# A change to a kernel

A Trainium2 kernel in Tile. Each change is traced through the code before it is run; then its result is given, and at the end why.

## The inputs

From the reference program:

~~~python
D_MODEL = 2048
BATCH = 1
SEQ = 512
DEPTH = 1
BRANCH_WIDTH = 1024
N_BRANCH = 3
A_HEADS = 8
A_KV_HEADS = 2
A_HEAD_DIM = 128
A_WIDTH = A_HEADS * A_HEAD_DIM
IDX_HEADS = 16
IDX_DIM = 64
TOPK_MAX = 256
IDX_SCALE = (IDX_DIM ** -0.5) * (IDX_HEADS ** -0.5)
A_SCALE = A_HEAD_DIM ** -0.5
B_HEADS = 8
B_Q_RANK = 512
B_KV_RANK = 256
B_NOPE = 128
B_ROPE = 64
B_QK_DIM = B_NOPE + B_ROPE
B_V = 128
B_WIDTH = B_HEADS * B_V
B_SCALE = B_QK_DIM ** -0.5
ROPE_THETA = 10000.0
N_MEM = 256
C_HEADS = 4
C_HEAD_DIM = 256
C_WIDTH = C_HEADS * C_HEAD_DIM
C_SCALE = C_HEAD_DIM ** -0.5
REL_BUCKETS = 32
REL_MAX_DIST = 128
Q_BLOCK = 128
EPS = 1e-6
IN_SIZES = (
    A_WIDTH,
    A_KV_HEADS * A_HEAD_DIM,
    A_KV_HEADS * A_HEAD_DIM,
    A_WIDTH,
    IDX_HEADS * IDX_DIM,
    IDX_DIM,
    IDX_HEADS,
    B_Q_RANK,
    B_KV_RANK,
    B_ROPE,
    B_WIDTH,
    C_WIDTH,
    C_WIDTH,
    N_BRANCH * D_MODEL,
)
IN_WIDTH = int(sum(IN_SIZES))
_drawn_inputs = setup_inputs
def setup_inputs(seed: int = 0) -> dict:
    key = jax.random.key(seed)
    ks = jax.random.split(key, 24)
    f32 = jnp.float32
    def nrm(k, shape, fan_in):
        return jax.random.normal(k, shape, f32) * (fan_in ** -0.5)
    def gain(k, shape):
        return 1.0 + 0.02 * jax.random.normal(k, shape, f32)
    x = jax.random.normal(ks[0], (BATCH, SEQ, D_MODEL), f32)
    mem = jax.random.normal(ks[1], (BATCH, N_MEM, D_MODEL), f32)
    positions = jnp.broadcast_to(jnp.arange(SEQ, dtype=jnp.int32)[None, :], (BATCH, SEQ))
    rel_bias = 0.5 * jax.random.normal(ks[2], (REL_BUCKETS, A_HEADS), f32)
    return {
        "x": x,
        "mem": mem,
        "positions": positions,
        "rel_bias": rel_bias,
        "norm_g": gain(ks[3], (DEPTH, D_MODEL)),
        "mem_norm_g": gain(ks[4], (DEPTH, D_MODEL)),
        "w_in": nrm(ks[5], (DEPTH, D_MODEL, IN_WIDTH), D_MODEL),
        "a_q_norm_g": gain(ks[6], (DEPTH, A_HEAD_DIM)),
        "a_k_norm_g": gain(ks[7], (DEPTH, A_HEAD_DIM)),
        "b_q_lat_norm_g": gain(ks[8], (DEPTH, B_Q_RANK)),
        "b_kv_lat_norm_g": gain(ks[9], (DEPTH, B_KV_RANK)),
        "w_b_uq": nrm(ks[10], (DEPTH, B_Q_RANK, B_HEADS * B_QK_DIM), B_Q_RANK),
        "w_b_ukv": nrm(ks[11], (DEPTH, B_KV_RANK, B_HEADS * (B_NOPE + B_V)), B_KV_RANK),
        "b_q_norm_g": gain(ks[12], (DEPTH, B_QK_DIM)),
        "b_k_norm_g": gain(ks[13], (DEPTH, B_QK_DIM)),
        "w_mem_kv": nrm(ks[14], (DEPTH, D_MODEL, 2 * C_WIDTH), D_MODEL),
        "c_q_norm_g": gain(ks[15], (DEPTH, C_HEAD_DIM)),
        "c_k_norm_g": gain(ks[16], (DEPTH, C_HEAD_DIM)),
        "w_branch": nrm(ks[17], (DEPTH, N_BRANCH, BRANCH_WIDTH, D_MODEL), BRANCH_WIDTH),
        "w_out": nrm(ks[18], (DEPTH, D_MODEL, D_MODEL), D_MODEL),
    }
def setup_inputs(seed=0):
    import zlib
    import numpy as np
    out = dict(_drawn_inputs(seed))
    spreads = {}
    factors = {'norm_g': 8.0,
     'mem_norm_g': 8.0,
     'a_q_norm_g': 8.0,
     'a_k_norm_g': 8.0,
     'b_q_lat_norm_g': 8.0,
     'b_kv_lat_norm_g': 8.0,
     'b_q_norm_g': 8.0,
     'b_k_norm_g': 8.0,
     'c_q_norm_g': 8.0,
     'c_k_norm_g': 8.0}
    for name, (base, spread) in spreads.items():
        noise = np.random.default_rng([zlib.crc32(name.encode()), seed]).standard_normal(out[name].shape)
        drawn = base * np.exp(spread * noise) if base else spread * noise
        out[name] = __import__('jax').numpy.asarray(drawn.astype(out[name].dtype))
    for name, factor in factors.items():
        out[name] = (out[name] * factor).astype(out[name].dtype)
    return out
~~~

## The kernel

This version passes the check below. Parts that the changes do not touch are left out, as marked.

~~~python
import math
from contextlib import ExitStack, contextmanager
import numpy as np
import concourse.bass as bass
import concourse.tile as tile
from concourse import mybir
from concourse._compat import with_exitstack
F32 = mybir.dt.float32
F32R = mybir.dt.float32r
BF = mybir.dt.bfloat16
I32 = mybir.dt.int32
AF = mybir.ActivationFunctionType
OP = mybir.AluOpType
AX = mybir.AxisListType
PSUM = bass.MemoryType.PSUM
DRAM = bass.MemoryType.DRAM
P = 128
T = 512
NT = T // P
D = 2048
KT = D // P
NM = 256
EPS = 1e-6
NEG = -1e30
LOW = -3.0e38
TOPK = 128
AQ, AK, AV, AZ, IQ, IK, IW = 0, 1024, 1280, 1536, 2560, 3584, 3648
BCQ, BCKV, BKPE, BZ = 3664, 4176, 4432, 4496
CQ, CZ, GA = 5520, 6544, 7568
IN_W = 13712
IDX_SCALE = (64 ** -0.5) * (16 ** -0.5)
A_SCALE = 128 ** -0.5
B_SCALE = 192 ** -0.5
C_SCALE = 256 ** -0.5
BUCKET_START = [LOW] + list(range(1, 17)) + [
    math.ceil(16 * 8.0 ** ((b - 16) / 16)) for b in range(17, 32)]
def constants():
    c = np.zeros((P, 33), np.float32)
    c[:, 0] = np.tile(np.asarray(BUCKET_START, np.float32), 4)
    c[:, 1:33] = (10000.0 ** (-np.arange(0, 64, 2) / 64)).astype(np.float32)[None]
    return c
PE = object()
EST = {}
STALL = []
class Engine:
    def __init__(self, plan, eng, kind):
        self._plan, self._eng, self._kind = plan, eng, kind
    def __getattr__(self, name):
        f = getattr(self._eng, name)
        if name == "dma_start":
            q = "q_" + self._kind
            return lambda *a, **k: self._plan.call(f, q, name, a, k)
        if self._kind == "pool":
            return f
        return lambda *a, **k: self._plan.call(f, self._kind, name, a, k)
class Plan:
    def __init__(self):
        self.clock = dict(pe=0.0, act=0.0, dve=0.0, dma=0.0)
        self.wrote, self.read = {}, {}
    @staticmethod
    def _aps(a, k):
        return [x for x in list(a) + list(k.values()) if isinstance(x, bass.AP)]
# ... lines 63 to 126 left out
    def done(name, book, but=None):
        return max((t for k, t in book.get(name, {}).items() if k != but), default=0.0)
    def ready(self, waits, slack, slack_pe):
        t = max([x.next_free() if isinstance(x, Ring) else self.done(x.tensor.name, self.wrote)
                 for x in waits if x is not PE], default=0.0)
        return t + (slack_pe if any(x is PE or isinstance(x, Ring) for x in waits) else slack)
class Slots:
    def __init__(self, plan, pool):
        self.plan, self.pool, self.past = plan, pool, {}
    def free(self, tag, n):
        past = self.past.get(tag, ())
        if len(past) < n:
            return 0.0
        return max(self.plan.done(past[-n], self.plan.read), self.plan.done(past[-n], self.plan.wrote))
    def tile(self, shape, dt, name, tag=None, bufs=1):
        tag = tag or name
        t = self.pool.tile(shape, dt, name=name, tag=tag, bufs=bufs)
        self.plan.read[t.tensor.name] = {"slot": self.free(tag, bufs)}
        self.past.setdefault(tag, []).append(t.tensor.name)
        return t
class Ring(Slots):
    def __init__(self, plan, pool, name, n, hold=False):
        super().__init__(plan, pool)
        self.name, self.n, self.hold, self.held = name, n, hold, set()
    def next_free(self):
        past = self.past.get(self.name, ())
        if len(past) >= self.n and past[-self.n] in self.held:
            return math.inf
        return self.free(self.name, self.n)
    def bank(self, shape):
        t = self.tile(shape, F32, self.name, self.name, self.n)
        if self.hold:
            self.held.add(t.tensor.name)
        return t
    def release(self, t):
        self.held.discard(t.tensor.name)
class Core:
    def __init__(self, nc, plan):
        self._nc = nc
        self.tensor = Engine(plan, nc.tensor, "pe")
        self.vector = Engine(plan, nc.vector, "dve")
        self.scalar = Engine(plan, nc.scalar, "act")
        self.gpsimd = Engine(plan, nc.gpsimd, "pool")
        self.sync = Engine(plan, nc.sync, "sync")
    def __getattr__(self, name):
        return getattr(self._nc, name)
def bc(ap, shape, axis):
    return ap.unsqueeze(axis).to_broadcast(shape)
FL = {}
class Flags(set):
    def __init__(self, plan):
        self.plan = plan
    def add(self, x):
        set.add(self, x)
        FL.setdefault(x, round(self.plan.clock["pe"] / 1e3, 1))
class Kern:
    LOOK = 4
    LOOK2 = 4
    Q0 = 1
    NRAW = 3
    def __init__(self, ctx, tc, A, out, dbg=None):
        self.plan = Plan()
        self.ctx, self.tc, self.nc, self.A, self.out = ctx, tc, Core(tc.nc, self.plan), A, out
        self.dbg = dbg or {}
    @contextmanager
    def slots(self, name, **k):
        with self.tc.tile_pool(name=name, bufs=1, **k) as p:
            yield Slots(self.plan, p)
    def rsqrt(self, pool, y, v, n):
        nc = self.nc
        t = pool.tile([P, n], F32, name="rs_t", tag="rs_t%d" % n, bufs=2)
        ii = pool.tile([P, n], I32, name="rs_i", tag="rs_i%d" % n, bufs=2)
        nc.vector.tensor_scalar(ii, v.bitcast(I32), 1, None, op0=OP.logical_shift_right)
        nc.vector.tensor_scalar(y.bitcast(I32), ii, -1.0, float(0x5F3759DF), op0=OP.mult, op1=OP.add)
        for _ in range(3):
            nc.vector.tensor_tensor(t, y, y, op=OP.mult)
            nc.vector.scalar_tensor_tensor(t, t, -0.5, v, op0=OP.mult, op1=OP.mult)
            nc.vector.scalar_tensor_tensor(y, t, 1.5, y, op0=OP.add, op1=OP.mult)
    def split(self, hi, lo, src, gain=None):
        nc = self.nc
        if gain is None:
            nc.scalar.activation(hi, src, AF.Copy)
            nc.vector.tensor_tensor(lo, src, hi, op=OP.subtract)
        else:
            nc.scalar.activation(hi, src, AF.Copy, scale=gain)
            nc.vector.scalar_tensor_tensor(lo, src, gain, hi, op0=OP.mult, op1=OP.subtract)
    def chunk(self, w, nk, cols, act, mode, nb, evac, need=None):
        self.chunks.append(dict(w=w, nk=nk, cols=cols, act=act, mode=mode, nb=nb, evac=evac, need=need))
    def stream(self):
        nc = self.nc
        mm = nc.tensor.matmul
        units, loads, lidx = [], [], {}
        for ci, c in enumerate(self.chunks):
            for k in range(c["nk"]):
                if k % 2 == 0:
                    loads.append((ci, k))
                lidx[ci, k] = len(loads) - 1
                units.append((ci, k))
        raw, hl = {}, {}
        nload = nsplit = 0
        def load_upto(n):
            nonlocal nload
            while nload < min(n, len(loads)):
                ci, k = loads[nload]
                c = self.chunks[ci]
                r = self.wp.tile([P, 2, 512], F32, name="wraw", tag="wraw", bufs=self.NRAW)
                nc.sync.dma_start(r[:, :, :c["cols"]],
                                  c["w"][k * P:(k + 2) * P, :].rearrange("(k p) c -> p k c", p=P))
                raw[nload] = r
                nload += 1
        def split_upto(n):
            nonlocal nsplit
            while nsplit < min(n, len(units)):
                ci, k = units[nsplit]
                j = lidx[ci, k]
                load_upto(j + self.NRAW)
                w = self.chunks[ci]["cols"]
                h = self.wp.tile([P, 512], F32R, name="whi", tag="whi", bufs=6)
                l = self.wp.tile([P, 512], F32R, name="wlo", tag="wlo", bufs=6)
                self.split(h[:, :w], l[:, :w], raw[j][:, k % 2, :w])
                hl[ci, k] = (h, l)
                nsplit += 1
# ... lines 249 to 252 left out
        for i, (ci, k) in enumerate(units):
            c = self.chunks[ci]
            split_upto(i + 1 + min(self.LOOK if c["nb"] == 4 else self.LOOK2, i))
            need = c["need"](k) if callable(c["need"]) else c["need"]
            while need and need not in self.flags:
                yield "stall"
            if k == 0:
                if c.get("pre"):
                    c["pre"]()
                c["ps"] = [self.pg.bank([P, 512]) for _ in range(c["nb"])]
            wh, wl = hl.pop((ci, k))
            ah, al = c["act"](k)
            s, e = k == 0, k == c["nk"] - 1
            for b in range(c["nb"]):
                p = c["ps"][b]
                if c["mode"] == "tm":
                    n = c["cols"]
                    sl = slice(b * P, (b + 1) * P)
                    mm(p[:, :n], ah[:, sl], wh[:, :n], start=s, stop=False)
                    mm(p[:, :n], ah[:, sl], wl[:, :n], start=False, stop=False)
                    mm(p[:, :n], al[:, sl], wh[:, :n], start=False, stop=e)
                else:
                    m = min(P, c["cols"] - b * P)
                    sl = slice(b * P, b * P + m)
                    mm(p[:m], wh[:, sl], ah, start=s, stop=False)
                    mm(p[:m], wh[:, sl], al, start=False, stop=False)
                    mm(p[:m], wl[:, sl], ah, start=False, stop=e)
                if not (e and b == c["nb"] - 1):
                    yield
            if e:
                c["evac"](c["ps"])
                yield
    SLACK = 0.0
    SLACK_PE = 1000.0
    GAP = 3
    BOOT = 4
    BACKLOG = 3000.0
    def defer(self, fs):
        for f in fs:
            self.later += [f] + [lambda: None] * (self.GAP - 1)
    def run(self, main, threads):
        live = [dict(gen=g, wait=()) for g in threads]
        def when(th):
            w = th["wait"]
            if isinstance(w, str):
                return 0.0 if w in self.flags else None
            return self.plan.ready(w or (), self.SLACK, self.SLACK_PE)
        def step(th):
            try:
                th["wait"] = next(th["gen"])
            except StopIteration:
                live.remove(th)
        def sweep():
            for th in list(live):
                for _ in range(4):
                    c = self.plan.clock
                    t = when(th)
                    if t is None or t > c["pe"] or max(c["dve"], c["act"]) > c["pe"] + self.BACKLOG:
                        break
                    step(th)
                    if th not in live or th["wait"] is None:
                        break
        def force():
            c = [(when(th), i) for i, th in enumerate(live) if when(th) not in (None, math.inf)]
            if self.later:
                self.later.pop(0)()
                return
            assert c, "deadlock"
            t, i = min(c)
            self.plan.clock["pe"] = max(self.plan.clock["pe"], t)
            step(live[i])
# ... lines 324 to 335 left out
    def setup(self):
        nc, A = self.nc, self.A
        cp = self.cp
        self.g_m = cp.tile([P, KT], F32, name="g_m")
        jp = cp.tile([P, P], I32, name="jp")
        nc.gpsimd.iota(jp, pattern=[[1, P]], base=0, channel_multiplier=-1)
        self.ident = cp.tile([P, P], F32, name="ident")
        warm = cp.tile([P, 1], F32, name="warm")
        nc.vector.memset(warm, 0.0)
        nc.scalar.activation(warm, warm, AF.Copy)
        nc.vector.tensor_scalar(self.ident, jp, 0.0, None, op0=OP.is_equal)
        self.identb = cp.tile([P, P], BF, name="identb")
        nc.vector.tensor_scalar(self.identb, jp, 0.0, None, op0=OP.is_equal)
        self.mneg = cp.tile([P, P], F32, name="mneg")
        nc.vector.tensor_scalar(self.mneg, jp, 0.0, NEG, op0=OP.is_gt, op1=OP.mult)
        self.mlow = cp.tile([P, P], F32, name="mlow")
        nc.vector.tensor_scalar(self.mlow, jp, 0.0, LOW, op0=OP.is_gt, op1=OP.mult)
        self.mnegb = cp.tile([P, P], BF, name="mnegb")
        nc.vector.tensor_copy(self.mnegb, self.mneg)
    def small_loads(self):
        nc, A, cp = self.nc, self.A, self.cp
        self.cst = cp.tile([P, 33], F32, name="cst")
        nc.gpsimd.dma_start(self.cst, A["consts"])
        def col(name, src, n):
            t = cp.tile([P, n], F32, name=name)
            nc.gpsimd.dma_start(t, src.rearrange("o (n p) -> p (o n)", p=P),)
            return t
# ... lines 363 to 371 left out
        self.g_bqr = cp.tile([P, 64], F32, name="g_bqr")
        nc.gpsimd.dma_start(self.g_bqr, A["b_q_norm_g"][:, P:].to_broadcast([P, 64]))
        self.g_bkr = cp.tile([P, 64], F32, name="g_bkr")
        nc.gpsimd.dma_start(self.g_bkr, A["b_k_norm_g"][:, P:].to_broadcast([P, 64]))
    def rotary_tables(self, pool):
        nc, A, cp = self.nc, self.A, self.cp
        pos = A["positions"]
        pi = pool.tile([P, NT], I32, name="pos_i")
        nc.gpsimd.dma_start(pi, pos.rearrange("o (n p) -> p (o n)", p=P))
        pf = pool.tile([P, NT], F32, name="pos_f")
        nc.vector.tensor_copy(pf, pi)
        n = NT * 32
        ang = pool.tile([P, NT, 32], F32, name="ang")
        nc.vector.tensor_tensor(ang, bc(pf, [P, NT, 32], 2), bc(self.cst[:, 1:33], [P, NT, 32], 1),
                                op=OP.mult)
        k = pool.tile([P, NT, 32], F32, name="rk")
        kh = pool.tile([P, NT, 32], F32, name="rkh")
        kl = pool.tile([P, NT, 32], F32, name="rkl")
        M = 12582912.0
# ... lines 391 to 393 left out
        nc.vector.tensor_tensor(kl, k, kh, op=OP.subtract)
        two_pi = 2 * math.pi
        c1 = float(np.float32(round(two_pi * 2 ** 9) / 2 ** 9))
# ... lines 397 to 404 left out
        self.sin = cp.tile([P, NT, 32], F32, name="sin")
        self.cos = cp.tile([P, NT, 32], F32, name="cos")
# ... lines 407 to 411 left out
    def sum_squares(self, pool, xs, dst):
        nc = self.nc
        junk = pool.tile([P, 1024], BF, name="junk", tag="junk")
        parts = pool.tile([P, 4], F32, name="parts", tag="parts", bufs=2)
        for i, x in enumerate(xs):
            nc.scalar.activation(junk[:, :x.shape[1]], x, AF.Square, accum_out=parts[:, i:i + 1])
        nc.vector.tensor_reduce(dst, parts[:, :len(xs)], axis=AX.X, op=OP.add)
# ... lines 419 to 422 left out
        def finish():
            k0, pt = prev
            ks = range(k0, k0 + per)
            ps = [pt[:, k - k0].rearrange("p a b -> p (a b)") for k in ks]
            for k, x in zip(ks, ps):
                nc.scalar.activation(hi[:, k], x, AF.Copy, scale=gain[:, k:k + 1])
            for k, x in zip(ks, ps):
                nc.vector.scalar_tensor_tensor(lo[:, k], x, gain[:, k:k + 1], hi[:, k], op0=OP.mult,
                                               op1=OP.subtract)
                self.flags.add("%s%d" % (name, k))
# ... lines 433 to 445 left out
    def mem_thread(self, pool, hi, lo):
# ... lines 447 to 451 left out
        ss = pool.tile([P, 2], F32, name="m_ss")
        v = pool.tile([P, 2], F32, name="m_v")
# ... lines 454 to 458 left out
    def x_thread(self, pool, hi, lo):
# ... lines 460 to 464 left out
        ss = pool.tile([P, NT], F32, name="x_ss")
        rs = pool.tile([P, NT], F32, name="x_rs")
        v = pool.tile([P, NT], F32, name="x_v")
        for t in range(NT):
            xs.append([])
            for q in range(2):
                x = pool.tile([P, 1024], F32, name="px", tag="px", bufs=8)
# ... lines 472 to 487 left out
    def spill_tile(self, key, nb, cols):
        t = self.dp.tile([P, nb, cols], F32, name="sp_" + key)
        self.sp[key] = t
        return t
    def to_dram(self, key, nb, cols, parts=P, scale=None):
        nc = self.nc
        dt = self.spill_tile(key, nb, cols)
        def evac(ps):
            for b in range(nb):
                st = self.wp.tile([P, 512], F32, name="stage", tag="stage", bufs=5)
                src, dst = ps[b][:parts, :cols], st[:parts, :cols]
                sc = 1.0 if scale is None else scale()[:, b:b + 1]
                if b % 2 == 0:
                    nc.scalar.activation(dst, src, AF.Copy, scale=sc)
                elif scale is None:
                    nc.vector.tensor_copy(dst, src)
                else:
                    nc.vector.tensor_scalar(dst, src, sc, None, op0=OP.mult)
                nc.gpsimd.dma_start(dt[:parts, b], dst)
            self.flags.add(key)
        return evac
    def tanh_to_dram(self, key):
        nc = self.nc
        dt = self.spill_tile(key, 4, 512)
        def evac(ps):
            for b in range(4):
                st = self.wp.tile([P, 512], F32, name="stage", tag="stage", bufs=5)
                nc.scalar.activation(st, ps[b], AF.Tanh, scale=0.5)
                nc.gpsimd.dma_start(dt[:, b], st)
            self.flags.add(key)
        return evac
    def latent_thread(self):
        nc = self.nc
        yield "bcq"
        for key, n, gain, (hi, lo) in (("bcq", 512, self.g_bl, self.cqT), ("bckv", 256, self.g_bk, self.ckT)):
            yield key
            raw = self.lp.tile([P, NT, 512], F32, name="lraw", tag="lraw", bufs=1)
            nc.gpsimd.dma_start(raw[:, :, :n], self.sp[key][:, :, :n])
            ss = self.lp.tile([P, NT], F32, name="l_ss", tag="l_ss")
            rs = self.lp.tile([P, NT], F32, name="l_rs", tag="l_rs")
            v = self.lp.tile([P, NT], F32, name="l_v", tag="l_v")
            yield [raw]
            junk = self.lp.tile([P, 512], BF, name="junk", tag="junk")
# ... lines 531 to 544 left out
    def kpe_thread(self):
# ... lines 546 to 548 left out
        raw = pool.tile([P, NT, 64], F32, name="kpe_raw")
        nc.gpsimd.dma_start(raw, self.sp["bckv"][:, :, 256:320])
        self.kpe_ss = pool.tile([P, NT], F32, name="kpe_ss")
        self.kpe = pool.tile([P, NT, 2, 64], F32, name="kpe")
        yield [raw]
        junk = pool.tile([P, 64], BF, name="junk64")
# ... lines 555 to 560 left out
    def rotate(self, pool, dst, src, g):
        nc = self.nc
        x = pool.tile([P, NT, 64], F32, name="ro_x", tag="ro_x")
        a = pool.tile([P, NT, 32], F32, name="ro_a", tag="ro_a")
        b = pool.tile([P, NT, 32], F32, name="ro_b", tag="ro_b")
# ... lines 566 to 573 left out
    def softmax(self, pool, pr, ps, scale, tag):
        nc = self.nc
        st = pool.tile([P, 4], F32, name=tag + "st", tag=tag + "st", bufs=2)
        nc.vector.tensor_reduce(st[:, 0:1], ps, axis=AX.X, op=OP.max, negate=True)
        nc.vector.tensor_tensor(st[:, 1:2], st[:, 0:1], scale, op=OP.mult)
        yield [st]
        nc.scalar.activation(pr, ps, AF.Exp, bias=st[:, 1:2], scale=scale, accum_out=st[:, 2:3])
        yield [st]
        nc.vector.reciprocal(st[:, 3:4], st[:, 2:3])
        nc.vector.tensor_scalar(pr, pr, st[:, 3:4], None, op0=OP.mult)
    def c_thread(self):
        nc = self.nc
        yield "bpool"
        with self.slots("cpool") as pool:
            def load(h):
                c, j = divmod(h, 2)
                sl = slice(j * 256, (j + 1) * 256)
                q = pool.tile([P, NT, 256], F32, name="c_q", tag="c_q")
                k = pool.tile([P, 2, 256], F32, name="c_k", tag="c_k")
                v = pool.tile([P, 2, 256], F32, name="c_v", tag="c_v")
                nc.gpsimd.dma_start(q, self.sp["cq%d" % c][:, :, sl])
                nc.gpsimd.dma_start(k, self.sp["ck%d" % c][:, :, sl])
                nc.gpsimd.dma_start(v, self.sp["cv%d" % c][:, :, sl])
                return q, k, v
            q, k, v = load(0)
            for h in range(4):
                c, j = divmod(h, 2)
                yield [q, k, v]
                ss = pool.tile([P, 6], F32, name="c_ss", tag="c_ss")
                rs = pool.tile([P, 6], F32, name="c_rs", tag="c_rs")
                vv = pool.tile([P, 6], F32, name="c_vv", tag="c_vv")
                junk = pool.tile([P, 256], BF, name="c_junk", tag="c_junk")
# ... lines 606 to 609 left out
                vh = pool.tile([P, 2, 256], F32R, name="c_vh", tag="c_vh")
                vl = pool.tile([P, 2, 256], F32R, name="c_vl", tag="c_vl")
                self.split(vh, vl, v)
                qh = pool.tile([P, 2, 512], F32R, name="c_qh", tag="c_qh")
                ql = pool.tile([P, 2, 512], F32R, name="c_ql", tag="c_ql")
                kh = pool.tile([P, 2, 256], F32R, name="c_kh", tag="c_kh")
                kl = pool.tile([P, 2, 256], F32R, name="c_kl", tag="c_kl")
# ... lines 617 to 639 left out
                for t2 in range(2):
                    pr = pool.tile([P, 2, 256], F32, name="c_pr", tag="c_pr")
                    ph = pool.tile([P, 2, 2, P], F32R, name="c_ph", tag="c_ph")
                    pl = pool.tile([P, 2, 2, P], F32R, name="c_pl", tag="c_pl")
# ... lines 644 to 677 left out
                    o = pool.tile([P, 2, 256], F32, name="c_o", tag="c_o", bufs=1)
# ... lines 679 to 682 left out
    def b_thread(self):
# ... lines 684 to 687 left out
        with self.slots("bpool") as pool:
            self.flags.add("bpool")
            def load(h):
                c, j = divmod(h, 2)
                q = pool.tile([P, NT, 192], F32, name="b_q", tag="b_q")
                kv = pool.tile([P, NT, 256], F32, name="b_kv", tag="b_kv")
                nc.gpsimd.dma_start(q, self.sp["uq%d" % c][:, :, j * 192:(j + 1) * 192])
                nc.gpsimd.dma_start(kv, self.sp["ukv%d" % c][:, :, j * 256:(j + 1) * 256])
                return q, kv
            q, kv = load(0)
            for h in range(8):
                yield [q, kv]
                ss = pool.tile([P, 8], F32, name="b_ss", tag="b_ss")
                rs = pool.tile([P, 8], F32, name="b_rs", tag="b_rs")
                vv = pool.tile([P, 8], F32, name="b_vv", tag="b_vv")
                junk = pool.tile([P, 192], BF, name="b_junk", tag="b_junk")
# ... lines 704 to 708 left out
                vh = pool.tile([P, NT, P], F32R, name="b_vh", tag="b_vh")
                vl = pool.tile([P, NT, P], F32R, name="b_vl", tag="b_vl")
                self.split(vh, vl, kv[:, :, P:])
                qr = pool.tile([P, NT, 64], F32, name="b_qr", tag="b_qr")
                self.rotate(pool, qr, q[:, :, P:], self.g_bqr)
                qh = pool.tile([P, 512], F32R, name="b_qh", tag="b_qh")
                ql = pool.tile([P, 512], F32R, name="b_ql", tag="b_ql")
                kh = pool.tile([P, 512], F32R, name="b_kh", tag="b_kh")
                kl = pool.tile([P, 512], F32R, name="b_kl", tag="b_kl")
                qs = pool.tile([P, 512], F32R, name="b_qs", tag="b_qs")
                rh = pool.tile([P, 512], F32R, name="b_rh", tag="b_rh")
                rl = pool.tile([P, 512], F32R, name="b_rl", tag="b_rl")
                def turn(src, n):
                    pt = self.pb.bank([P, 512])
                    for t in range(NT):
                        nc.tensor.transpose(pt[:n, t * P:(t + 1) * P], src(t), self.ident)
                    return pt
# ... lines 726 to 734 left out
                kr = pool.tile([P, NT, P], F32, name="b_kr", tag="b_kr")
# ... lines 736 to 753 left out
                for tp in (0, 1):
                    ph = pool.tile([P, NT, 2, P], F32R, name="b_ph", tag="b_ph")
                    pl = pool.tile([P, NT, 2, P], F32R, name="b_pl", tag="b_pl")
                    for i in range(2):
                        t = 2 * tp + i
                        S = (t + 1) * P
# ... lines 760 to 766 left out
                        pr = pool.tile([P, 512], F32, name="b_pr", tag="b_pr", bufs=2)
                        yield from self.softmax(pool, pr[:, :S], pg[:, :S], rs[:, t:t + 1], "b_")
                        yield [pr, self.pb]
                        pt = self.pb.bank([P, NT, P])
                        for b in range(t + 1):
                            nc.tensor.transpose(pt[:, b], pr[:, b * P:(b + 1) * P], self.ident)
                        yield [pt]
                        self.split(ph[:, :t + 1, i], pl[:, :t + 1, i], pt[:, :t + 1])
                    yield [ph, pl, vh, vl, self.pb]
                    po = self.pb.bank([P, 2, P])
                    nblk = 2 * tp + 2
                    for b in range(nblk):
                        i0 = 0 if b < nblk - 1 else 1
                        for n, (x, y) in enumerate(((vh, ph), (vh, pl), (vl, ph))):
                            nc.tensor.matmul(po[:, i0:], x[:, b], y[:, b, i0:],
# ... lines 782 to 784 left out
                    o = pool.tile([P, 256], F32, name="b_o", tag="b_o", bufs=2)
                    nc.scalar.activation(o, po.rearrange("p a b -> p (a b)"), AF.Copy)
                    nc.gpsimd.dma_start(
                        self.sp["oB%d" % (h // 4)][:, h % 4, tp * 256:(tp + 1) * 256], o)
            yield "idx"
        self.flags.add("B")
    def idx_thread(self):
# ... lines 792 to 794 left out
        with self.slots("ipool") as pool:
            ikw = pool.tile([P, 512], F32, name="ikw")
            nc.gpsimd.memset(ikw, 0.0)
            nc.gpsimd.dma_start(ikw[:80], self.sp["ikw"][:80, 0])
            def load(hp):
                c, j = divmod(hp, 4)
                q = pool.tile([P, 512], F32, name="i_q", tag="i_q", bufs=2)
                nc.gpsimd.dma_start(q, self.sp["iq%d" % c][:, j])
                return q
            q = load(0)
            kh = pool.tile([P, 512], F32R, name="i_kh")
            kl = pool.tile([P, 512], F32R, name="i_kl")
            yield [ikw]
            for o in (0, 64):
                nc.scalar.activation(kh[o:o + 64], ikw[:64], AF.Copy)
                nc.vector.tensor_tensor(kl[o:o + 64], ikw[:64], kh[:64], op=OP.subtract)
            yield [self.pa]
            pt = self.pa.bank([P, NT, P])
            for t in range(NT):
                nc.tensor.transpose(pt[:, t], ikw[:, t * P:(t + 1) * P], self.ident)
            yield [pt]
            iw = pool.tile([P, NT, 16], F32, name="iw")
            nc.scalar.activation(iw, pt[:, :, 64:80], AF.Copy, scale=IDX_SCALE)
            sc = [None] + [pool.tile([P, (t + 1) * P], F32, name="sc%d" % t) for t in range(1, NT)]
            pend = None
            def finish(pd, t, h):
                S = (t + 1) * P
                r = pool.tile([P, 512], F32, name="i_r", tag="i_r", bufs=2)
                nc.scalar.activation(r[:, :S], pd[:, :S], AF.Relu)
                if h == 0:
                    nc.vector.tensor_scalar(sc[t], r[:, :S], iw[:, t, 0:1], None, op0=OP.mult)
                else:
                    nc.vector.scalar_tensor_tensor(sc[t], r[:, :S], iw[:, t, h:h + 1], sc[t],
                                                   op0=OP.mult, op1=OP.add)
            for hp in range(8):
                yield [q]
                s0 = pool.tile([P, 512], F32R, name="i_s0", tag="i_s0", bufs=2)
                s1 = pool.tile([P, 512], F32R, name="i_s1", tag="i_s1", bufs=2)
                nc.scalar.activation(s0[:64], q[:64], AF.Copy)
                nc.vector.tensor_tensor(s0[64:], q[:64], s0[:64], op=OP.subtract)
                nc.scalar.activation(s1[64:], q[64:], AF.Copy)
                nc.vector.tensor_tensor(s1[:64], q[64:], s1[64:], op=OP.subtract)
                if hp < 7:
                    q = load(hp + 1)
                for t in range(1, NT):
                    for a, st in ((0, s0), (1, s1)):
                        S = (t + 1) * P
                        yield [s0, s1, kh, kl, self.pa]
                        pd = self.pa.bank([P, 512])
                        nc.tensor.matmul(pd[:, :S], st[:, t * P:S], kh[:, :S], start=True, stop=False)
                        nc.tensor.matmul(pd[:, :S], st[:, t * P:S], kl[:, :S], start=False, stop=True)
                        if pend:
                            yield [pend[0]]
# ... lines 848 to 852 left out
            ones = pool.tile([P, 512], F32, name="i_one")
            nc.vector.memset(ones, 1.0)
            mx = pool.tile([P, 8], F32, name="i_mx")
            for t in range(1, NT):
                S = (t + 1) * P
                nc.vector.tensor_tensor(sc[t][:, t * P:], sc[t][:, t * P:], self.mlow, op=OP.add)
                wk = pool.tile([P, 512], F32, name="i_wk", tag="i_wk")
# ... lines 860 to 866 left out
                eq = pool.tile([P, 512], F32, name="i_eq", tag="i_eq")
                cm = pool.tile([P, 512], F32, name="i_cm", tag="i_cm")
                cnt = pool.tile([P, 2], F32, name="i_cnt", tag="i_cnt", bufs=2)
# ... lines 870 to 883 left out
    def a_prepare(self):
        nc, A, pool = self.nc, self.A, self.ap
        pq = self.a_pq = pool.tile([P, T], F32, name="pq")
        pk = self.a_pk = pool.tile([P, NT, 32], F32, name="pk")
        pi = pool.tile([P, T], I32, name="pi", tag="a_st", bufs=2)
        pos = A["positions"]
        nc.gpsimd.dma_start(pi, bass.AP(tensor=pos.tensor, offset=pos.offset, ap=[[0, P], [1, T]]))
        ki = pool.tile([P, NT, 32], I32, name="ki")
        rb = pool.tile([P, 2, 8], F32, name="rb")
# ... lines 893 to 899 left out
        akv = pool.tile([P, NT, 512], F32, name="akv", tag="bm", bufs=4)
# ... lines 901 to 905 left out
        df = pool.tile([P, 8], F32, name="df")
        nc.vector.tensor_tensor(df, rb[:, 0], rb[:, 1], op=OP.subtract)
        tab = self.a_tab = pool.tile([P, 3, 8, 4], BF, name="tab")
        nc.gpsimd.memset(tab, 0.0)
        pc = pool.tile([P, 3, 8], BF, name="pc")
# ... lines 911 to 917 left out
        ss = pool.tile([P, NT, 2], F32, name="a_ss")
        rs = pool.tile([P, NT, 2], F32, name="a_rs")
        junk = self.a_junk = pool.tile([P, P], BF, name="a_junk")
# ... lines 921 to 924 left out
        vh = pool.tile([P, NT, 256], F32R, name="a_vh")
        vl = pool.tile([P, NT, 256], F32R, name="a_vl")
        self.split(vh, vl, akv[:, :, 256:])
        yield [ss]
        vv = pool.tile([P, NT * 2], F32, name="a_vv")
# ... lines 930 to 935 left out
        kh = pool.tile([P, 2, T], F32R, name="a_kh")
        kl = pool.tile([P, 2, T], F32R, name="a_kl")
# ... lines 938 to 945 left out
    def a_bias(self, t, bm):
        nc, pool = self.nc, self.ap
        S = (t + 1) * P
        for b in range(t + 1):
            for jh in range(2):
                yield [self.rb]
                pb = self.rb.bank([P, 16, 8, 4])
                for jq in range(2):
                    j0 = jh * 16 + jq * 8
                    st = pool.tile([P, 8, P], BF, name="a_st", tag="a_st", bufs=2)
# ... lines 956 to 970 left out
    def a_heads(self, t, g):
        nc, pool = self.nc, self.ap
        (kh, kl), (vh, vl) = self.a_k, self.a_v
        ring = self.ra
        S = (t + 1) * P
        vs = slice(g * P, (g + 1) * P)
        def til(shape, dt, name, bufs=1):
            return pool.tile(shape, dt, name="a%d_%s" % (g, name), tag="a%d_%s" % (g, name), bufs=bufs)
        def load(j):
            q = til([P, 2, P], F32, "q", 2)
            nc.gpsimd.dma_start(q, self.sp["aq%d" % g][:, t, j * 256:(j + 1) * 256])
            return q
# ... lines 983 to 1055 left out
    def a_bias_thread(self):
# ... lines 1057 to 1059 left out
        with self.slots("apool") as self.ap:
# ... lines 1061 to 1063 left out
            for t in range(NT):
# ... lines 1065 to 1067 left out
                self.bm[t] = [self.ap.tile([P, 4, 512], F32, name="bm", tag="bm", bufs=4) for _ in range(2)]
# ... lines 1069 to 1073 left out
    def a_thread(self, g):
        yield "a ready"
        for t in range(NT):
            yield from self.a_heads(t, g)
            self.flags.add("A%d %d" % (g, t))
    def z_chunk(self, n, c, col):
# ... lines 1080 to 1082 left out
        def pre():
            o = self.tp.tile([P, 4, 512], F32, name="z_o", tag="ld", bufs=2)
            nc.gpsimd.dma_start(o, self.sp["o%s%d" % (key, c)])
            box["o"] = o
        def evac(ps):
            ths = []
            for b in range(4):
                th = self.tp.tile([P, 512], F32, name="z_t", tag="tmp", bufs=4)
                nc.scalar.activation(th, ps[b], AF.Tanh, scale=0.5)
                nc.vector.scalar_tensor_tensor(th, th, 1.0, ps[b], op0=OP.add, op1=OP.mult)
                ths.append(th)
            def rest(b, th):
                nc.vector.scalar_tensor_tensor(th, th, 0.5, box["o"][:, b], op0=OP.mult, op1=OP.mult)
                self.split(self.uh[:, 4 * c + b], self.ul[:, 4 * c + b], th)
                self.flags.add("u%d%d" % (n, 4 * c + b))
            self.defer([lambda b=b, th=th: rest(b, th) for b, th in enumerate(ths)])
        self.chunk(self.A["w_in"][0, :, col:col + 512], KT, 512, self.act_h, "fm", 4, evac, key)
        self.chunks[-1]["pre"] = pre
    def branch_chunk(self, i, n, c):
        nc = self.nc
        box = {}
        def pre():
            g = self.tp.tile([P, 4, 512], F32, name="y_g", tag="ld", bufs=2)
            nc.gpsimd.dma_start(g, self.sp["g%d%d" % (n, c)])
            box["g"] = g
        def evac(ps):
            ts = []
            for b in range(4):
                t = self.m[:, 4 * c + b]
                if i:
                    t = self.tp.tile([P, 512], F32, name="y_t", tag="tmp", bufs=4)
                nc.vector.scalar_tensor_tensor(t, box["g"][:, b], 1.0, ps[b], op0=OP.add, op1=OP.mult)
                ts.append(t)
            def rest(b, t):
                d = 4 * c + b
                m = self.m[:, d]
                if i == 1:
                    nc.vector.tensor_tensor(m, m, t, op=OP.add)
                else:
                    nc.vector.tensor_tensor(t, m, t, op=OP.add)
                    self.split(self.mh[:, d], self.ml[:, d], t)
                    self.flags.add("m%d" % d)
# ... lines 1125 to 1130 left out
    def out_chunk(self, c):
# ... lines 1132 to 1136 left out
        def pre():
            g = self.tp.tile([P, 4, 512], F32, name="x_r", tag="ld", bufs=2)
            nc.gpsimd.dma_start(g, x[:, :, cs])
            box["x"] = g
        def evac(ps):
            for b in range(4):
                t = self.tp.tile([P, 512], F32, name="o_t", tag="tmp", bufs=4)
                nc.vector.scalar_tensor_tensor(t, ps[b], 0.5, box["x"][:, b], op0=OP.mult, op1=OP.add)
                nc.sync.dma_start(o[:, b, cs], t)
# ... lines 1146 to 1148 left out
    def build(self):
        ctx, tc, A = self.ctx, self.tc, self.A
        self.flags, self.sp, self.chunks, self.later = Flags(self.plan), {}, [], []
        pool = lambda n, **k: ctx.enter_context(self.slots(n, **k))
        self.cp = pool("cp")
        self.wp = pool("wp")
# ... lines 1155 to 1158 left out
        self.pg = Ring(self.plan, ctx.enter_context(tc.tile_pool(name="pg", bufs=4, space=PSUM)), "pg", 4)
        banks = ctx.enter_context(ExitStack())
        ring = lambda n, k, hold=False: Ring(self.plan, banks.enter_context(
            tc.tile_pool(name=n, bufs=k, space=PSUM)), n, k, hold)
        self.pa, self.pb = ring("pa", 2), ring("pb", 2)
        def swap_rings():
            banks.close()
            self.ra, self.rb = ring("ra", 3, True), ring("rb", 1)
# ... lines 1167 to 1169 left out
        self.mem_rs = self.cp.tile([P, 2], F32, name="mem_rs")
        hh = self.hp.tile([P, KT, T], F32R, name="hh", tag="hh")
        hl = self.hp.tile([P, KT, T], F32R, name="hl", tag="hl")
        self.act_h = lambda k: (hh[:, k], hl[:, k])
        self.mask = [self.pers.tile([P, (t + 1) * P], F32, name="mask%d" % t) for t in range(NT)]
        win = A["w_in"][0]
        spool = ExitStack()
        sp = spool.enter_context(self.slots("spool"))
        lpool = ExitStack()
        tpool = ExitStack()
        memh = sp.tile([P, KT, NM], F32R, name="memh")
        meml = sp.tile([P, KT, NM], F32R, name="meml")
        def swap_to_latents():
            spool.close()
            self.lp = lpool.enter_context(self.slots("lpool"))
            self.cqT = [self.lp.tile([P, 4, T], F32R, name="cqT%d" % i) for i in range(2)]
            self.ckT = [self.lp.tile([P, 2, T], F32R, name="ckT%d" % i) for i in range(2)]
        def swap_to_tail():
            ppool.close()
            self.tp = tpool.enter_context(self.slots("tpool"))
            self.uh = self.tp.tile([P, 8, T], F32R, name="uh")
            self.ul = self.tp.tile([P, 8, T], F32R, name="ul")
            self.m = self.tp.tile([P, KT, T], F32, name="m")
        def swap_h():
            self.mh = self.hp.tile([P, KT, T], F32R, name="mh", tag="hh")
            self.ml = self.hp.tile([P, KT, T], F32R, name="ml", tag="hl")
        def pre(f):
            self.chunks[-1]["pre"] = f
        wm = A["w_mem_kv"][0]
        for c in range(4):
            key = ("ck0", "ck1", "cv0", "cv1")[c]
            self.chunk(wm[:, c * 512:(c + 1) * 512], KT, 512, lambda k: (memh[:, k], meml[:, k]), "tm", 2,
                       self.to_dram(key, 2, 512, scale=lambda: self.mem_rs), lambda k: "mem%d" % k)
        self.chunk(win[:, BCQ:BCQ + 512], KT, 512, self.act_h, "tm", 4, self.to_dram("bcq", 4, 512), "x")
        pre(swap_to_latents)
        self.chunk(win[:, BCKV:BCKV + 320], KT, 320, self.act_h, "tm", 4, self.to_dram("bckv", 4, 320))
        for c in range(2):
            self.chunk(win[:, CQ + c * 512:CQ + (c + 1) * 512], KT, 512, self.act_h, "tm", 4,
                       self.to_dram("cq%d" % c, 4, 512))
        wu = A["w_b_uq"][0]
        for c in range(4):
            self.chunk(wu[:, c * 384:(c + 1) * 384], 4, 384,
                       lambda k: (self.cqT[0][:, k], self.cqT[1][:, k]), "tm", 4,
                       self.to_dram("uq%d" % c, 4, 384), "bcqT")
        wk = A["w_b_ukv"][0]
        for c in range(4):
            self.chunk(wk[:, c * 512:(c + 1) * 512], 2, 512,
                       lambda k: (self.ckT[0][:, k], self.ckT[1][:, k]), "tm", 4,
                       self.to_dram("ukv%d" % c, 4, 512), "bckvT")
        self.chunk(win[:, AK:AK + 512], KT, 512, self.act_h, "tm", 4, self.to_dram("akv", 4, 512), "kpe")
        pre(lambda: (lpool.close(), self.flags.add("latents done")))
        self.chunk(win[:, IK:IK + 80], KT, 80, self.act_h, "fm", 1, self.to_dram("ikw", 1, 512, 80))
        for c in range(2):
            self.chunk(win[:, IQ + c * 512:IQ + (c + 1) * 512], KT, 512, self.act_h, "fm", 4,
                       self.to_dram("iq%d" % c, 4, 512))
        for c in range(2):
            self.chunk(win[:, AQ + c * 512:AQ + (c + 1) * 512], KT, 512, self.act_h, "tm", 4,
                       self.to_dram("aq%d" % c, 4, 512))
        for key in "ABC":
            for c in range(2):
                self.spill_tile("o%s%d" % (key, c), 4, 512)
        for n in (2, 1, 0):
            for c in range(4):
                col = GA + n * D + c * 512
                self.chunk(win[:, col:col + 512], KT, 512, self.act_h, "fm", 4,
                           self.tanh_to_dram("g%d%d" % (n, c)))
        zcol = (AZ, BZ, CZ)
        for i, n in enumerate((2, 1, 0)):
            for c in range(2):
                self.z_chunk(n, c, zcol[n] + c * 512)
                if i == 0 and c == 0:
                    self.chunks[-1]["need"] = "A"
                    f0 = self.chunks[-1]["pre"]
                    self.chunks[-1]["pre"] = lambda f0=f0: (swap_to_tail(), f0())
            for c in range(4):
                self.branch_chunk(i, n, c)
                if i == 2 and c == 0:
                    f1 = self.chunks[-1]["pre"]
                    self.chunks[-1]["pre"] = lambda f1=f1: (swap_h(), f1())
        for c in range(4):
            self.out_chunk(c)
        self.g_m = self.cp.tile([P, KT], F32, name="g_m")
        self.mem_in = [sp.tile([P, 2, 512], F32, name="px", tag="px", bufs=8) for _ in range(4)]
# ... lines 1253 to 1262 left out
def hybrid_block_kernel(ctx: ExitStack, tc: tile.TileContext, A, out):
    Kern(ctx, tc, A, out).build()
_INS = ["x", "mem", "positions", "rel_bias", "norm_g", "mem_norm_g", "w_in", "a_q_norm_g", "a_k_norm_g",
        "b_q_lat_norm_g", "b_kv_lat_norm_g", "w_b_uq", "w_b_ukv", "b_q_norm_g", "b_k_norm_g", "w_mem_kv",
        "c_q_norm_g", "c_k_norm_g", "w_branch", "w_out"]
def kernel(**inputs):
# ... lines 1269 to 1273 left out
    A = {name: nc.dram_tensor(name, a.shape, mybir.dt.from_np(a.dtype), kind="ExternalInput").ap()
         for name, a in arrays.items()}
    out = nc.dram_tensor("out", (1, T, D), F32, kind="ExternalOutput").ap()
# ... lines 1277 to 1281 left out
~~~

## The check

Each version is built for the chip and then run in the instruction-level simulator with its race detector on. The run must end, and the outputs must be finite and agree with the reference within bounds. A version can fail by a data race, a semaphore race, a deadlock, NaN or inf, wrong values, a read of memory that it has not written, or a refusal by the build. The simulator fills memory that was never written with NaN and refuses most reads of bytes that still belong to an earlier tile. Tile gives a tile its slot at its first write; tiles of one tag take their slots in the order in which the code first writes them, while other ready work may be reordered; a deadlock over slots is found when the kernel is built. The race detector takes semaphore waits and drains, with what follows from them, as order. Queue order serves between TensorE's matmuls and transposes, except in the row-tile case below; on another engine it does not order a compute instruction's write after an earlier compute instruction's read, whatever the distance. It also counts as data races, when nothing orders them, two engines on one PSUM bank and 32-partition quadrant, reads included; two matmuls from different row tiles of one tiling mode into one bank and quadrant; and two Pool instructions in which different Q7 cores both read or both write the same 16 partitions, the cores being counted from each operand's start partition. A wait on an engine's compute instruction covers its earlier compute instructions. Most reads of SBUF or PSUM bytes last written under another tensor's name are refused, padding included.

## Change 1, to the kernel above

~~~diff
--- before.py
+++ after.py
@@ -211,7 +211,7 @@
             nc.scalar.activation(hi, src, AF.Copy, scale=gain)
             nc.vector.scalar_tensor_tensor(lo, src, gain, hi, op0=OP.mult, op1=OP.subtract)
     def chunk(self, w, nk, cols, act, mode, nb, evac, need=None):
-        self.chunks.append(dict(w=w, nk=nk, cols=cols, act=act, mode=mode, nb=nb, evac=evac, need=need))
+        self.chunks.append(dict(w=w if isinstance(w, list) else [w], nk=nk, cols=cols, act=act, mode=mode, nb=nb, evac=evac, need=need))
     def stream(self):
         nc = self.nc
         mm = nc.tensor.matmul
@@ -230,8 +230,11 @@
                 ci, k = loads[nload]
                 c = self.chunks[ci]
                 r = self.wp.tile([P, 2, 512], F32, name="wraw", tag="wraw", bufs=self.NRAW)
-                nc.sync.dma_start(r[:, :, :c["cols"]],
-                                  c["w"][k * P:(k + 2) * P, :].rearrange("(k p) c -> p k c", p=P))
+                c0 = 0
+                for w in c["w"]:
+                    c1 = c0 + w.shape[1]
+                    nc.sync.dma_start(r[:, :, c0:c1], w[k * P:(k + 2) * P, :].rearrange("(k p) c -> p k c", p=P))
+                    c0 = c1
                 raw[nload] = r
                 nload += 1
         def split_upto(n):
@@ -282,8 +285,8 @@
             if e:
                 c["evac"](c["ps"])
                 yield
-    SLACK = 0.0
-    SLACK_PE = 1000.0
+    SLACK = 500.0
+    SLACK_PE = 1500.0
     GAP = 3
     BOOT = 4
     BACKLOG = 3000.0
@@ -793,9 +796,8 @@
         yield "C"
         yield "iq1"
         with self.slots("ipool") as pool:
-            ikw = pool.tile([P, 512], F32, name="ikw")
-            nc.gpsimd.memset(ikw, 0.0)
-            nc.gpsimd.dma_start(ikw[:80], self.sp["ikw"][:80, 0])
+            ikw = pool.tile([P, NT, 80], F32, name="ikw")
+            nc.gpsimd.dma_start(ikw, self.sp["bckv"][:, :, 320:400])
             def load(hp):
                 c, j = divmod(hp, 4)
                 q = pool.tile([P, 512], F32, name="i_q", tag="i_q", bufs=2)
@@ -804,17 +806,17 @@
             q = load(0)
             kh = pool.tile([P, 512], F32R, name="i_kh")
             kl = pool.tile([P, 512], F32R, name="i_kl")
-            yield [ikw]
+            yield [ikw, self.pa]
+            pt = self.pa.bank([P, 512])
+            for t in range(NT):
+                nc.tensor.transpose(pt[:64, t * P:(t + 1) * P], ikw[:, t, :64], self.ident)
+            yield [pt]
             for o in (0, 64):
-                nc.scalar.activation(kh[o:o + 64], ikw[:64], AF.Copy)
-                nc.vector.tensor_tensor(kl[o:o + 64], ikw[:64], kh[:64], op=OP.subtract)
-            yield [self.pa]
-            pt = self.pa.bank([P, NT, P])
-            for t in range(NT):
-                nc.tensor.transpose(pt[:, t], ikw[:, t * P:(t + 1) * P], self.ident)
-            yield [pt]
+                nc.scalar.activation(kh[o:o + 64], pt[:64], AF.Copy)
+            for o in (0, 64):
+                nc.vector.tensor_tensor(kl[o:o + 64], pt[:64], kh[:64], op=OP.subtract)
             iw = pool.tile([P, NT, 16], F32, name="iw")
-            nc.scalar.activation(iw, pt[:, :, 64:80], AF.Copy, scale=IDX_SCALE)
+            nc.scalar.activation(iw, ikw[:, :, 64:], AF.Copy, scale=IDX_SCALE)
             sc = [None] + [pool.tile([P, (t + 1) * P], F32, name="sc%d" % t) for t in range(1, NT)]
             pend = None
             def finish(pd, t, h):
@@ -1202,7 +1204,8 @@
                        self.to_dram(key, 2, 512, scale=lambda: self.mem_rs), lambda k: "mem%d" % k)
         self.chunk(win[:, BCQ:BCQ + 512], KT, 512, self.act_h, "tm", 4, self.to_dram("bcq", 4, 512), "x")
         pre(swap_to_latents)
-        self.chunk(win[:, BCKV:BCKV + 320], KT, 320, self.act_h, "tm", 4, self.to_dram("bckv", 4, 320))
+        self.chunk([win[:, BCKV:BCKV + 320], win[:, IK:IK + 80]], KT, 400, self.act_h, "tm", 4,
+                   self.to_dram("bckv", 4, 400))
         for c in range(2):
             self.chunk(win[:, CQ + c * 512:CQ + (c + 1) * 512], KT, 512, self.act_h, "tm", 4,
                        self.to_dram("cq%d" % c, 4, 512))
@@ -1218,7 +1221,6 @@
                        self.to_dram("ukv%d" % c, 4, 512), "bckvT")
         self.chunk(win[:, AK:AK + 512], KT, 512, self.act_h, "tm", 4, self.to_dram("akv", 4, 512), "kpe")
         pre(lambda: (lpool.close(), self.flags.add("latents done")))
-        self.chunk(win[:, IK:IK + 80], KT, 80, self.act_h, "fm", 1, self.to_dram("ikw", 1, 512, 80))
         for c in range(2):
             self.chunk(win[:, IQ + c * 512:IQ + (c + 1) * 512], KT, 512, self.act_h, "fm", 4,
                        self.to_dram("iq%d" % c, 4, 512))
~~~

### Trace

1. The diff, hunk by hunk.
 - `chunk`: stores `w` as a list, wrapping a lone AP.
 - `load_upto`: one `nc.sync.dma_start` per list element into column ranges `c0:c1` of the `wraw` tile.
 - `SLACK` goes 0 to 500, `SLACK_PE` 1000 to 1500.
 - `idx_thread` input: `ikw` becomes `[P, NT, 80]`, loaded from `self.sp["bckv"][:, :, 320:400]`; the memset goes.
 - `idx_thread` keys: four transposes into `pt[:64]` of one `pa` bank, then `kh`, `kl` from `pt[:64]`; `iw` comes from `ikw`.
 - `build`: the `bckv` chunk becomes 400 columns from two weight ranges.
 - `build`: the `ikw` chunk is removed, and with it its spill tile and flag.

2. List handling. Calls that pass an AP, such as `win[:, col:col + 512]`, become one-element lists. For those, `c0 = 0`, `c1 = w.shape[1]` = 512, 384, or the chunk's width, equal to `c["cols"]`: the `wu` slice is 384 wide with cols 384, and `wk` is 512. For the new chunk, c1 runs 320 then 400, so the ranges are 0:320 and 320:400, meeting exactly, and 400 equals `cols`. The loop name `w` is local to `load_upto`; `split_upto` has its own `w`. Lines 249 to 252 are left out and cannot be examined for another use of `c["w"]`.

3. The weight tile. Is every byte that the split reads written? For k = 0 the rows are 0:256, for k = 6 768:1024, for k = 14 1792:2048; the two DMAs write `r[:, 0:2, 0:320]` and `r[:, 0:2, 320:400]`. The source is `[128, 2, 80]` after the rearrange and so is the destination. The split reads `raw[j][:, k % 2, :400]`, wholly covered. Do the two completions both gate it? They write disjoint bytes of one tile, and the reader overlaps both, so a dependency on each is recorded. The slot passes to the new tile only after the previous occupant's readers release it, and the second DMA belongs to that same tile. The Trainium skill's DMA page says that nothing orders DMAs on the engines except a completion semaphore. Since these two never touch a common byte, neither needs the other.

4. The matmuls. Mode `"tm"` with `n` = 400 writes `p[:, :400]`, 1600 bytes in a 2048-byte bank, with `wh[:, :400]` moving. The Trainium skill's PSUM page limits an output to one bank, 512 fp32 columns; 400 fits. Each of four banks gets 16 × 3 matmuls, start on the first, and each bank belongs to one group. Evacuation reads `ps[b][:128, :400]`, writes `st[:128, :400]` (stage is 512 wide) and DMAs to `dt[:128, b]`, whose shape is `[P, 4, 400]`. Sizes match for b = 0, 1, 2, 3.

5. Other readers of `sp["bckv"]`. `latent_thread` takes `[:, :, :256]` into `raw[:, :, :256]`; `kpe_thread` takes `256:320`. Both ranges still hold the same columns, since the first weight range is still BCKV to BCKV + 320. The row pitch changes, but the slices are APs on the tile and follow it.

6. Who writes columns 320:400 before `idx_thread` loads them? Four evacuation DMAs, one per token block, each of all 400 columns, under the same DRAM tile. The thread starts after `"C"` and `"iq1"`. The `iq1` flag is raised in a chunk evacuated after `bckv`, so the writes come first in program order and the DRAM tile's dependency holds the load. No missing bytes.

7. Contents. `IK` = 3584 and `IW` = 3648, so the 80 columns are 64 key dims then 16 head weights. `ikw[p, t, :]` is token t·128 + p. Formerly the layout was feature by token, and the transposed columns 64:80 gave `iw[p, t, :]`; now `ikw[:, :, 64:]` has that layout directly, `[128, 4, 16]`, with the same scale. Is a normalisation missing? `bckv` passes no `scale`, and neither did the old `ikw` chunk; both use `act_h`. Same value by the same three-product sum.

8. The transposes. For t = 0, input `ikw[:, 0, :64]` is `[128, 64]`, identity `[128, 128]`, output `pt[:64, 0:128]`; t = 3 writes `384:512`. One bank, 64 partitions, fully written. All types are F32, as in `turn`, which has the same output form with `n` rows. So `pt[d, token]` is the key transposed, what `ikw[:64]` held before. The removed memset existed to fill rows 80 to 127 for a 128-row transpose; that reader is gone and the new tile is filled by its DMA.

9. The split. ACT writes `kh[0:64]` then `kh[64:128]` from `pt[:64]`; VectorE then writes `kl[0:64]` and `kl[64:128]` as `pt[:64]` minus `kh[:64]`. Operands: one PSUM input and one SBUF input, within the skill's limit of one PSUM tensor for VectorE. Output starts at 0 and 64, 64 partitions each. SBUF outputs are allowed from both engines.

10. Could ACT's second read of the bank meet VectorE's first read? `kl[0:64]` depends by data only on the first ACT write, so a race seems possible. However, Tile's bank tracker serialises any same-bank pair of two engines within a tensor, and the pair is one `pt`. The second ACT comes earlier in the code, so VectorE waits for it. The later `pd` in that bank is a new tile, first written after `pt`'s accessors release it. Closed.

11. Banks and deadlock. `yield [ikw, self.pa]` precedes `bank`, and every access to `pt` is issued before the first `pd`. In the loop, `pend` keeps one older bank beside the new one, two of two, unchanged. The slack constants only move `when(th)`: infinity plus 500 remains infinity, and held rings still block. They reorder thread steps by estimate; flags and ring waits still gate them. The ring users in the left-out lines cannot be traced, which leaves a small residue.

12. The removed chunk. Its flag `"ikw"` has no printed waiter: `idx_thread` yields `"C"` and `"iq1"`. The `pre` that closes `lpool` is attached right after the `AK` chunk and stays on it. `ikw` shrinks from 2048 to 1280 bytes per partition, so space falls.

13. Weighing. No certain fault was met. The riskiest new access is the pair of engines reading `pt[:64]`, closed by the same-tensor bank serialisation; second is the changed step order from the slack, only partly visible. The forecast is a pass.

Verdict before the run: it passes the check (chance of passing: 88 in 100).

### Result

The version passed the check.

## Why change 1 passed

A near version deadlocked:

~~~text
DeadlockException: Deadlock detected!
Tile wraw_159 (needed by I-160, InstDMACopy from kernel.py::122) is waiting for a slot of tag 'wraw' (without tag= or offset=, a tile's tag is its name) of pool 'wp' (bufs=3); all of that tag's slots are held by wraw_153, wraw_155, wraw_157.
If the tiles on a line above must be live at the same time, raise bufs= for their tag or give some of them another tag.
  line 1280, in kernel: with tile.TileContext(nc) as tc:
~~~

From that version to this one:

~~~diff
--- before.py
+++ after.py
@@ -233,8 +233,7 @@
                 c0 = 0
                 for w in c["w"]:
-                    n = w.shape[1]
-                    nc.sync.dma_start(r[:, :, c0:c0 + n],
-                                      w[k * P:(k + 2) * P, :].rearrange("(k p) c -> p k c", p=P))
-                    c0 += n
+                    c1 = c0 + w.shape[1]
+                    nc.sync.dma_start(r[:, :, c0:c1], w[k * P:(k + 2) * P, :].rearrange("(k p) c -> p k c", p=P))
+                    c0 = c1
                 raw[nload] = r
                 nload += 1
~~~

The easiest break is in the loop that issues the two weight loads. `load_upto(n)` uses its parameter as the bound: `while nload < min(n, len(loads))`. Inside that loop the passing version names its column ends `c0` and `c1`, so `n` keeps its value. The first split asks for `load_upto(j + self.NRAW)` with j = 0 and `NRAW = 3`, a bound of three tiles for the three `wraw` slots, and the loop stops there until a split needs more.

The near version wrote `n = w.shape[1]`. After the first load `n` is 512 instead of the bound that `load_upto` was called with. The loop goes on requesting tiles before `split_upto` has issued a split of the first one. The message fits: `wraw_159` waits while `wraw_153`, `wraw_155` and `wraw_157` hold all three slots.

The bound is ordinary Python scoping, read from the code; the slot count is in the message. Why the later splits could not free a slot is not in the message. The printed lines do not settle it either: a split reads only its own loaded `wraw` tile and writes `whi` and `wlo` slots.

The other risk, ACT and VectorE reading `pt[:64]`, is held by Tile's same-bank serialisation within one tensor.

On a chip. No chip run of this version is shown, and a pass in the simulator leaves that open.

The trace in hindsight. The forecast was right. Steps 3, 6 and 10 carried it: the split column ranges cover all 400 columns, the `bckv` writes precede the load, and the shared bank is serialised.

Step 2 examined only the loop name `w`; it did not test the loop's names against the parameter `n`, the place where the near version broke.

Step 11 is false in "infinity plus 500": infinity comes only from a `Ring`, and `ready` then adds `slack_pe`, now 1500. The sum stays infinite, so its conclusion stands.

Steps 2 and 11 left doubts about unseen lines and step order. The pass settles both for the checker on this build.

To carry over. When an edit adds a local name inside a prefetch loop, check it against the enclosing function's parameters, above all the loop bound. An overwritten bound can request more tiles than the tag has slots before any consumer is issued.
